# A change to a kernel

A Trainium2 kernel in raw Bass. Each change is traced through the code before it is run; then its result is given, and at the end why.

## The inputs

From the reference program:

~~~python
D_MODEL = 1024
BATCH = 1
SEQ = 256
DEPTH = 1
MLA_HEADS = 8
MLA_NOPE = 64
MLA_ROPE = 32
MLA_V = 64
MLA_QK = MLA_NOPE + MLA_ROPE
MLA_Q_RANK = 256
MLA_KV_RANK = 128
RET_HEADS = 4
RET_DK = 64
RET_DV = 128
CHUNK = 128
Q_BLOCK = 128
D_FF = 4 * D_MODEL
ROPE_BASE = 10000.0
EPS = 1e-5
MLA_WIDTH = MLA_HEADS * MLA_V
RET_WIDTH = RET_HEADS * RET_DV
MIX_WIDTH = MLA_WIDTH + RET_WIDTH
ALPHA = (2.0 * DEPTH) ** 0.25
BETA = (8.0 * DEPTH) ** -0.25
IN_SPLITS = (MLA_Q_RANK, MLA_KV_RANK, MLA_ROPE,
             RET_HEADS * RET_DK, RET_HEADS * RET_DK, RET_WIDTH, RET_WIDTH)
IN_WIDTH = sum(IN_SPLITS)
IN_OFFSETS = tuple(int(v) for v in np.cumsum(IN_SPLITS)[:-1])
N_META = 16
DN_HEADS = 4
DN_HEAD_DIM = 128
DN_WIDTH = DN_HEADS * DN_HEAD_DIM
DN_CONV = 4
DN_CHUNK = 64
SB_HEADS = 8
SB_HEAD_DIM = 64
SB_WIDTH = SB_HEADS * SB_HEAD_DIM
SB_BLOCK = 128
N_BRANCH = 2
IN_COLS = 4 * DN_WIDTH + 2 * DN_HEADS + 3 * SB_WIDTH + N_BRANCH * D_MODEL
COL_DN_V0 = 2 * DN_WIDTH
def setup_inputs(seed=0):
    out = dict(first_inputs(seed))
    for name, value in second_inputs(seed + 1).items():
        if name != "x":
            out[name + "_2"] = value
    return out
def setup_inputs(seed=0):
    import zlib
    import numpy as np
    out = dict(_drawn_inputs(seed))
    spreads = {}
    factors = {'b_ada': 5.507,
     'mla_q_norm': 8.0,
     'w_uq': 5.159,
     'mla_kv_norm': 8.0,
     'ret_gn_g': 8.0,
     'ret_gn_b': 33.669,
     'ln2_b': 2.765,
     'meta_tokens_2': 4.302,
     'b_gate_2': 8.0,
     'dn_a_log_2': 4.862,
     'dn_norm_g_2': 8.0,
     'ln1_b_2': 2.687,
     'router_group_b_2': 28.537,
     'router_expert_b_2': 32.023,
     'ln2_b_2': 2.852}
    for name, (base, spread) in spreads.items():
        noise = np.random.default_rng([zlib.crc32(name.encode()), seed]).standard_normal(out[name].shape)
        drawn = base * np.exp(spread * noise) if base else spread * noise
        out[name] = __import__('jax').numpy.asarray(drawn.astype(out[name].dtype))
    for name, factor in factors.items():
        out[name] = (out[name] * factor).astype(out[name].dtype)
    return out
~~~

## The kernel

This version passes the check below. Parts that the changes do not touch are left out, as marked.

~~~python
from collections import namedtuple
from contextlib import ExitStack
import numpy as np
import concourse.bass as bass
from concourse import mybir
ALU = mybir.AluOpType
ACT = mybir.ActivationFunctionType
AX = mybir.AxisListType.X
F32 = mybir.dt.float32
I32 = mybir.dt.int32
P = 128
DM = 1024
KD = DM // P
T = 2
NT = T * P
EPS = 1e-5
ALPHA = 2.0 ** 0.25
# ... lines 18 to 22 left out
RH, RDK, RDV = 4, 64, 128
# ... lines 24 to 27 left out
META = 16
# ... lines 29 to 35 left out
    at, n = {}, 0
# ... lines 37 to 39 left out
        at[name] = n
# ... lines 41 to 43 left out
AT = chunk_plan()
FIXED = 6
BIG = 2
KNOWN = FIXED + 2
# ... lines 48 to 67 left out
FIXED_END = AT["experts"] + 3 * FIXED // 2 + KNOWN - FIXED
# ... lines 69 to 99 left out
def const_array():
# ... lines 101 to 109 left out
    lg = np.log(1.0 - 2.0 ** (-5.0 - np.arange(RH)))
    sc = RDK ** -0.5
# ... lines 112 to 144 left out
def build(nc, IN, out):
    ctx = ExitStack()
    with ctx:
# ... lines 148 to 161 left out
        S = namedtuple("Semaphores", names)(*[ctx.enter_context(nc.semaphore("s_" + n)) for n in names])
        landed = [S.landed0, S.landed1, S.landed2, S.landed3, S.landed4, S.landed5, S.landed6, S.landed7,
                  S.landed8, S.landed9, S.landed10]
        psum = ctx.enter_context(nc.psum_tensor("psum", [P, 8, 512], F32))
# ... lines 166 to 168 left out
        rowB = sb("rowB", [P, 2, 2, DM])
        gnB = sb("gnB", [P, 2, RH * RDV])
        X = sb("X", [P, T, DM])
        hT = sb("hT", [P, KD, L2])
# ... lines 173 to 182 left out
        def arena(off, *shape):
            n = int(np.prod(shape))
            assert off + n <= SCR, (off, n)
            a = scr[:, off:off + n]
            if len(shape) == 2:
                return a.rearrange("p (a b) -> p a b", b=shape[1])
            if len(shape) == 3:
                return a.rearrange("p (a b c) -> p a b c", b=shape[1], c=shape[2])
            return a
        stat = small[:, 0:24].rearrange("p (t n s) -> p t n s", t=2, s=6)
        mv = small[:, 24:28].rearrange("p (t s) -> p t s", s=2)
# ... lines 194 to 250 left out
        SK = scr[:, 16896:17664].rearrange("p (j n q) -> p j n q", j=2, n=3)
# ... lines 252 to 286 left out
        b_ = lambda n: psum[:, n, :]
# ... lines 288 to 295 left out
        def tr_count(i, t):
            return 2 * (i - 1) + t + 1
# ... lines 298 to 331 left out
        def group_wait(eng, g):
            if ends_chunk(g):
                eng.wait_ge(S.used, GROUPS[g][0] + 1)
            else:
                eng.wait_ge(S.g2_mm, EARLY + sum(not ends_chunk(n) for n in range(g + 1)))
        def tok(t):
            return slice(0, META) if t == 2 else slice(META + t * P, META + (t + 1) * P)
# ... lines 339 to 360 left out
        def zk_at(h):
            return psum[:, ZB[h % 4], 0:384]
        osT = arena(10276 + 5 * 1088, 4, NT)
# ... lines 364 to 369 stand in the diff
        side_before = EARLY - 1 + sum(not ends_chunk(g) for g in range(len(GROUPS)))
        def side_wait(eng, i):
            if i == 0:
                eng.wait_ge(S.g2_mm, EARLY)
            elif i % 4 == 3:
                eng.wait_ge(S.used, AT["dn_z"] + i // 4 + 1)
            else:
                eng.wait_ge(S.g2_mm, side_before + 3 * (i // 4) + i % 4 + 1)
        def pe_side(pe, mm, i, ks=range(KD)):
            n = AT["dn_z"] + i // 4
            if i % 4 == 0:
                landed_wait(pe, n)
            earlier = [j for j in range(i) if SIDE_BANK[j] == SIDE_BANK[i]]
            if earlier:
                pe.wait_ge(S.side_ev, earlier[-1] + 1)
            w = ring_at(n).rearrange("p (k n) -> p k n", k=KD)
            o = psum[:, SIDE_BANK[i], 0:NT]
            for k in ks:
                if i < 4:
                    last = mm(o, hT[:, k, tok(i // 2)], w[:, k, (i % 2) * NT:(i % 2 + 1) * NT],
# ... lines 390 to 393 left out
            if KD - 1 in ks:
                last.then_inc(S.used if i % 4 == 3 else S.g2_mm, 1)
        def act_side(act, i):
# ... lines 397 to 403 left out
            ins.then_inc(S.side_ev, 1)
        def pe_second(pe, mm, transposes, out_proj, raw_transposes, keep_warm):
            tr = nc.tensor.transpose
            landed_wait(pe, AT["sb_qkv"] + 2)
# ... lines 408 to 422 left out
            for g, (n, m, form) in enumerate(GROUPS):
                if g == 0 or ends_chunk(g - 1):
                    landed_wait(pe, n)
# ... lines 426 to 441 left out
                last.then_inc(S.used if ends_chunk(g) else S.g2_mm, 1)
# ... lines 443 to 467 left out
            for t, b in enumerate((3, 7, 4)):
                if t == 0:
                    pe.wait_ge(S.side_ev, 1)
# ... lines 471 to 476 left out
            pe.wait_ge(S.side_ev, 4)
# ... lines 478 to 484 left out
            pe.wait_ge(S.side_ev, 5)
# ... lines 486 to 514 left out
            pe.wait_ge(S.side_ev, 7)
# ... lines 516 to 521 left out
            pe.wait_ge(S.side_ev, 10)
# ... lines 523 to 535 left out
            pe.wait_ge(S.side_ev, 12)
# ... lines 537 to 640 left out
            pe.wait_ge(S.side_ev, 15)
# ... lines 642 to 670 left out
            pe.wait_ge(S.side_ev, 16)
# ... lines 672 to 690 left out
            def branch(i, m, o, src):
# ... lines 692 to 694 left out
                last.then_inc(S.br_mm if m < KD - 1 else S.used, 1)
            def delta_branch(m):
                if m == 0:
                    landed_wait(pe, AT["branch"])
                if m == 1:
                    pe.wait_ge(S.side_ev, N_SIDE)
# ... lines 701 to 713 left out
            pe.wait_ge(S.side_ev, 18)
# ... lines 715 to 735 left out
            landed_wait(pe, AT["branch"] + 1)
            for m in range(KD):
                branch(1, m, psum[:, ZB[m // 2], m % 2 * NT:(m % 2 + 1) * NT], osT)
            pe.wait_ge(S.rt_x, 2)
# ... lines 740 to 746 stand in the diff
            act.wait_ge(S.g2_mm, 1)
            sc.copy(sbv[:, 0, :], b_(6)).then_inc(S.g2_ev, 1)
            act_side(act, 0)
            act.wait_ge(S.in_dn, 48)
# ... lines 751 to 754 left out
            def evac(g):
                group_wait(act, g)
                b = psum[:, g % 4, :]
                if g < 12:
                    ins = sc.copy(raw[:, g, 3:3 + L2], b[:, 0:L2])
                elif g < 20:
                    ins = sc.activation(sbT[:, g - 12, :], b[:, 0:L2], ACT.Copy, scale=SD ** -0.5 if g < 16 else 1.0)
                elif g < 21:
                    ins = sc.copy(sbv[:, 1, :], b)
                else:
                    ins = sc.copy(sbvm[:, :, :].rearrange("p a d -> p (a d)"), b[:, 0:P])
                ins.then_inc(S.g2_ev, 1)
            def norm_roots(first):
                for i in range(first, first + 4):
# ... lines 769 to 807 left out
            sc.copy(M2[0:META, 1024:1088], psum[0:META, 5, 0:64]).then_inc(S.rd_a, 1)
# ... lines 809 to 818 left out
            sc.copy(x8(M6)[HIGH, :, HIGH], two(0)[HIGH, :, HIGH]).then_inc(S.rd_a, 1)
# ... lines 820 to 852 left out
            log_keep(1)
            act_side(act, 19)
            weights(1)
            act.wait_ge(S.side_ev, N_SIDE)
            late = gat[:, RAW_FROM - 4:2 * KD, :]
            sc.activation(late, late, ACT.Sigmoid).then_inc(S.side_ev, 1)
            ln_sqrt(5, 0)
            act.wait_ge(S.xn_tr, tr_count(4, 0))
            for k in range(KD):
# ... lines 862 to 869 stand in the diff
            act_experts(act, link, ln_sqrt)
        def dve_second(dve, v, link, chain, residual, normalise, to_hT, proj_wait):
            for a in (ba, dN, kdN):
# ... lines 873 to 938 left out
            v.tensor_tensor(kdN[0:META, 2, :], psum[0:META, 6, META - 1:64:META], dN[0:META, 2, :],
                            ALU.subtract).then_inc(S.dnp, 1)
# ... lines 941 to 952 left out
            for t in range(3):
                r = slice(0, META) if t == 2 else slice(0, P)
                n = META if t == 2 else P
                src = psum[r, t, :].rearrange("p (h d) -> p h d", d=P)
# ... lines 957 to 986 left out
            for r, n in ((1, 3), (2, 6), (3, 8)):
# ... lines 988 to 990 left out
                if r == 2:
                    dve.wait_ge(S.side_ev, 4)
# ... lines 993 to 1070 left out
            def branch_wait(i, m):
                if m < KD - 1:
                    dve.wait_ge(S.br_mm, i * (KD - 1) + m + 1)
                else:
                    dve.wait_ge(S.used, AT["branch"] + i + 1)
            def delta_branch_out(m):
                branch_wait(0, m)
                v.tensor_tensor(mrg[:, m, :], psum[:, 7 if m % 2 == 0 else 3, 0:NT], gat[:, m, :], ALU.mult)\
# ... lines 1079 to 1087 left out
            dve.wait_ge(S.side_ev, 4 + KD)
# ... lines 1089 to 1093 left out
            z_evac(0)
            delta_branch_out(2)
            keep(1, 3)
            keep(1, 4)
# ... lines 1098 to 1108 stand in the diff
            last.then_inc(S.rt_x, 1)
            dve.wait_ge(S.side_ev, N_SIDE + 1)
            for q in range(4):
                branch_wait(1, 2 * q + 1)
                v.tensor_tensor(mtmp[:, q % 2], b_(ZB[q]).rearrange("p (a b) -> p a b", a=2),
                                gat[:, 8 + 2 * q:10 + 2 * q, :], ALU.mult).then_inc(S.mg, 1)
                dve.wait_ge(S.mg, KD + q + 1)
# ... lines 1116 to 1134 stand in the diff
            link(v.scalar_tensor_tensor(X[:, 1, :], X[:, 1, :], mv[:, 1, 0:1], rowB[:, 0, 0, :], ALU.subtract, ALU.mult))
            dve.wait_ge(S.ln_s, ln_count(5, 1))
            link(v.reciprocal(rstd[:, 1:2], sd[:, 1:2]))
            def shift_rows(half):
                f = slice(half * 512, (half + 1) * 512)
                return v.scalar_tensor_tensor(X[:, 1, f], X[:, 1, f], rstd[:, 1:2], rowB[:, 0, 1, f], ALU.mult, ALU.add)
            shift_rows(0).then_inc(S.xn, 1)
            dve_experts(dve, v, link, chain, shift_rows)
        def pool_tail(pool, link, affine, rows):
            pool.wait_ge(S.on, 1)
            pool.dma_start(Rw, IN["router_w"].rearrange("p (k n) -> p k n", k=KD)).then_inc(S.in_rt, 16)
            pool.dma_start(rb, IN["router_b"].partition_broadcast(P)).then_inc(S.in_rt, 16)
            pool.wait_ge(S.in_rt, 32)
            pool.wait_ge(S.zo, 2)
            nc.gpsimd.tensor_tensor(RwG, Rw, V("g3").unsqueeze(2).broadcast_to([P, KD, 36]), ALU.mult)
            nc.gpsimd.tensor_tensor(RwB, Rw, V("b3").unsqueeze(2).broadcast_to([P, KD, 36]), ALU.mult).then_inc(S.rt_x, 1)
            pool.wait_ge(S.mgd, 4)
            rows(4, 0, S.in_row0)
            pool.dma_start(gain_rows, IN["rows"][5].rearrange("a (b n) -> (a b) n", n=NT)).then_inc(S.in_row1, 16)
            pool.wait_ge(S.in_row0, 48)
            pool.wait_ge(S.xn_tr, tr_count(4, 0))
            link(nc.gpsimd.tensor_tensor(X[:, 0, :], X[:, 0, :], rowB[:, 0, 0, :], ALU.mult))
# ... lines 1157 to 1163 stand in the diff
            pool_experts(pool, link, affine)
        gain_rows = sm2[0:8, 128:128 + NT]
# ... lines 1166 to 1175 stand in the diff
            return arena(off, T, *shape)
        lg = rt(0, NG)
        every = arena(8, T * NG, EG)
        gmx, ohg, gex, gsum = rt(80, 1), rt(84, NG), rt(92, NG), rt(100, 1)
        oh1, oh2, both_oh = (arena(5504 + 64 * n, T * NG, EG) for n in range(3))
        m1, m2, tall = (arena(104 + 8 * n, T * NG, 1) for n in range(3))
# ... lines 1182 to 1220 left out
        yg = rowB[:, 0, 0, :]
# ... lines 1222 to 1224 left out
        first = arena(6688, T, P)
# ... lines 1226 to 1232 left out
        last_row = [arena(n, 512) for n in (0, 512, 1312, 5408)]
        extra_slot = [arena(6944 + CH * n, CH) for n in range(WHOLE - RING)]
        combB = arena(1824, 2, NT)
        eg_s = rowB[:, 0, 0, :].rearrange("p (a b) -> p a b", a=2)
# ... lines 1237 to 1259 stand in the diff
                last = mm(counts, C("ones"), mem[:, t, :], start=(t == 0), stop=(t == T - 1))
            last.then_inc(S.lg_mm, 1)
            mm(psum[:, 5, 0:NE], C("sbmul"), mem[:, 0, :], start=True, stop=True)
            mm(psum[:, 5, NE:2 * NE], C("ones"), mem[:, 0, :], start=True, stop=False)
# ... lines 1264 to 1267 left out
            last.then_inc(S.lg_mm, 1)
            keep_warm(6, 2)
            def rank_products():
                pe.wait_ge(S.cmb, 3)
                mm(psum[0:1, 5, ORDER_AT:ORDER_AT + RANKED], C("num")[0:RANKED, 0:1], at_rank, start=True, stop=True)
                mm(psum[:, 5, RANKS_AT:RANKS_AT + RANKED], C("ones")[0:RANKED, :], rank_diag, start=True, stop=True)\
                    .then_inc(S.lg_mm, 1)
# ... lines 1275 to 1292 left out
        def pe_gathered(pe, mm, keep_warm, rank_products, last_gains):
# ... lines 1294 to 1304 left out
            def next_tokens():
# ... lines 1306 to 1308 left out
                last.then_inc(S.lg_mm, 1)
            def full_table():
# ... lines 1311 to 1313 left out
                last.then_inc(S.lg_mm, 1)
# ... lines 1315 to 1334 left out
            def gate_up(p):
                group = GROUPS_E[p]
                w = P // len(group)
                for e in group:
                    if GATE[e] != LAST_GATES[1]:
                        landed_wait(pe, GATE[e])
# ... lines 1341 to 1347 left out
                for k in range(KD):
                    if p == 0 and k == 4:
                        pe.wait_ge(S.xgv, 1)
                    if p == NP - 1 and k == KD // 2:
                        landed_wait(pe, LAST_GATES[1])
                    for i, e in enumerate(group):
                        last = mm(psum[i * w:(i + 1) * w, 2, :], xg[p % 2][:, k, i * w:(i + 1) * w],
                                  block_of(GATE[e], k), start=(k == 0), stop=(k == KD - 1))
                        if k == KD - 1:
                            last.then_inc(S.used, 1)
                    if p == 0 and k in (0, 1, 3, 5):
                        last.then_inc(S.lg_mm, 1)
# ... lines 1360 to 1389 left out
            def down(p, halves=(0, 1)):
                group = GROUPS_E[p]
                w = P // len(group)
                if p < NP - 1:
                    for e in group[::2]:
                        landed_wait(pe, DOWN[e])
# ... lines 1396 to 1398 left out
                for half in halves:
                    if p == NP - 1:
                        landed_wait(pe, DOWN[group[2 * half]])
                    for f in range(2):
                        for i, e in enumerate(group):
# ... lines 1404 to 1406 left out
                            if half == 1 and f == 1 and e % 2:
                                last.then_inc(S.used, 1)
# ... lines 1409 to 1430 left out
        def pe_dense(pe, mm):
# ... lines 1432 to 1435 left out
            last.then_inc(S.xn_tr, 1)
# ... lines 1437 to 1442 left out
            def down(s):
                e = TURNS[s]
                n = DOWN[e]
                landed_wait(pe, n)
                if e in GROUPS_E[-1]:
                    landed_wait(pe, n + 1 if e in GROUPS_E[-1][:2] else n - 1)
# ... lines 1449 to 1455 left out
                last.then_inc(S.used if e % 2 else S.d_mm, 1)
            def gate_up(s):
                e = TURNS[s]
                n = GATE[e]
                landed_wait(pe, n)
                if n == LAST_GATES[0]:
                    landed_wait(pe, LAST_GATES[1])
# ... lines 1463 to 1467 left out
                for i in range(2):
                    for f in range(2):
                        for k in range(KD):
# ... lines 1471 to 1473 left out
                            if s == 2 and i == f == k == 0:
                                last.then_inc(S.lg_mm, 5)
                last.then_inc(S.used, 1)
# ... lines 1477 to 1499 left out
        def gains_out(act, q):
            act.wait_ge(S.gains, q + 1)
            nc.scalar.copy(last_row[q], b_(3)).then_inc(S.gains_v, 1)
# ... lines 1503 to 1505 left out
        def act_gathered(act):
            def gathered(p):
                act.wait_ge(S.xg, p + 2 if p else 1)
                nc.scalar.copy(xg[p % 2][:, 0:4, :].rearrange("p k n -> p (k n)"), b_(0)).then_inc(S.xgv if p else S.eg, 1)
            gathered(0)
            for p in range(NP):
                act.wait_ge(S.used, GATE[GROUPS_E[p][-1]] + 1)
# ... lines 1513 to 1517 left out
                if p < NP - 1:
                    act.wait_ge(S.used, DOWN[GROUPS_E[p][-1]] + 1)
# ... lines 1520 to 1528 left out
        def act_dense(act):
            act.wait_ge(S.xn_tr, 10)
            nc.scalar.copy(hT[:, :, tok(1)], psum[:, 2:4, :].rearrange("p a (k n) -> p (a k) n", n=P)).then_inc(S.hT, 1)
            act.wait_ge(S.hrow, 32)
            for s, e in enumerate(TURNS):
# ... lines 1534 to 1536 left out
                nc.scalar.copy(combB[:, e % 2, :], psum[:, 2 * (e % 2), 0:NT]).then_inc(S.cB_ev, 1)
                act.wait_ge(S.used, GATE[e] + 1)
                nc.scalar.activation(eg_s[:, e % 2, :], b_(2 * (e % 2)), ACT.Silu).then_inc(S.eg, 1)
            for q in range(4):
                gains_out(act, q)
        def dve_experts(dve, v, link, chain, shift_rows):
# ... lines 1543 to 1550 stand in the diff
            link(v.scalar_tensor_tensor(by_tile[:, 1, :], raw_logits[:, NG:36], rstd[:, 1:2], shift[:, NG:36],
                                        ALU.mult, ALU.add))
            gl = lg[:, :, :]
            def group_choice():
                yield v.tensor_reduce(gmx, gl, AX, ALU.max)
                yield v.tensor_tensor(ohg, gl, gmx.broadcast_to([P, T, NG]), ALU.is_equal)
                yield v.tensor_tensor(ohg, ohg, C("tie", 0, NG).unsqueeze(1).broadcast_to([P, T, NG]), ALU.mult)
                yield v.tensor_reduce(tq, ohg, AX, ALU.max)
                yield v.tensor_tensor(ohg, ohg, tq.broadcast_to([P, T, NG]), ALU.is_equal)
                yield v.tensor_tensor(gex, gl, gmx.broadcast_to([P, T, NG]), ALU.subtract)
            def first_max(x, mx, oh, other):
# ... lines 1562 to 1564 left out
                link(v.tensor_tensor(oh, x, mx.broadcast_to([P, T * NG, EG]), ALU.is_equal))
                next(other, None)
                link(v.tensor_tensor(oh, oh, C("tie", 0, EG).unsqueeze(1).broadcast_to([P, T * NG, EG]), ALU.mult))
# ... lines 1568 to 1570 left out
                link(v.tensor_tensor(oh, oh, tall.broadcast_to([P, T * NG, EG]), ALU.is_equal))
# ... lines 1572 to 1580 left out
            v.tensor_tensor(mem[:, :, :].rearrange("p t (g e) -> p (t g) e", g=NG), both_oh,
                            in_group.broadcast_to([P, T * NG, EG]), ALU.mult).then_inc(S.cmb, 1)
# ... lines 1583 to 1599 left out
            dve.wait_ge(S.lg_mm, 4)
# ... lines 1601 to 1605 left out
            dve.wait_ge(S.lg_mm, 5)
# ... lines 1607 to 1640 left out
            dve.wait_ge(S.lg_mm, 6)
# ... lines 1642 to 1669 left out
            def mean_and_gain(t):
                link(half_stats(t, 1))
                v.bn_aggr(mv[:, t, :], stat[:, t, :, :].rearrange("p n s -> p (n s)")).then_inc(S.ln_v, 1)
                dve.wait_ge(S.ln_v, ln_count(6, t))
# ... lines 1674 to 1702 left out
        def dve_gathered(dve, v, choice_weights):
# ... lines 1704 to 1745 left out
            dve.wait_ge(S.lg_mm, 9)
# ... lines 1747 to 1755 left out
            def picks(p):
                shift = past[:, 12:16]
# ... lines 1758 to 1769 left out
            for p in range(NP):
# ... lines 1771 to 1777 left out
                if p >= 2:
                    dve.wait_ge(S.used, DOWN[GROUPS_E[p - 2][-1]] + 1)
                v.tensor_copy(turned[p % 2], psum[:, 3, 0:256]).then_inc(S.cTv, 1)
                if p == 0:
                    dve.wait_ge(S.lg_mm, 12)
# ... lines 1783 to 1788 left out
                dve.wait_ge(S.used, DOWN[GROUPS_E[p][-1]] + 1)
# ... lines 1790 to 1827 left out
        def pool_dense(pool):
            for s in range(NE):
                pool.wait_ge(S.eu, s + 1)
                pool.wait_ge(S.cB_ev, s + 1)
                if s >= 4:
                    if s % 2:
                        pool.wait_ge(S.used, DOWN[TURNS[s - 4]] + 1)
# ... lines 1835 to 1852 left out
        def ring_at(n):
            assert slots[n] < WHOLE
            return ring[:, slots[n], :] if slots[n] < RING else extra_slot[slots[n] - RING]
# ... lines 1856 to 1878 left out
        def landed_wait(eng, n):
            eng.wait_ge(landed[slots[n]], sum(16 * transfers(m) for m in range(n + 1) if slots[m] == slots[n]))
        @block.sync
        def _(sp):
            sp.dma_start(X[:, :, :], IN["x"].rearrange("(t p) d -> p t d", p=P)).then_inc(S.in_x, 16)
            sp.dma_start(C("ident"), IN["consts"][:, 0:P]).then_inc(S.in_cst, 16)
            sp.dma_start(crow, IN["c_row"]).then_inc(S.in_cst, 16)
            sp.dma_start(col[:, :], IN["cols"]).then_inc(S.in_col, 16)
# ... lines 1887 to 1891 left out
            def pieces():
                a, b = PIECED
                sp.wait_ge(S.perm, 1)
                first_gate, second_gate = expert(gate_of[a]), expert(gate_of[b])
                for i, (lo, hi) in enumerate(SLOT_PIECES):
                    if i < 4:
                        sp.wait_ge(S.lg_mm, (7, 8, 10, 11)[i])
                    else:
                        sp.wait_ge(S.used, AT["experts"] + 2)
# ... lines 1901 to 1903 left out
            def last_downs():
                numbers = [expert(e) for e in GROUPS_E[-1]]
                for half in range(2):
                    for e, number in zip(GROUPS_E[-1], numbers):
                        a = (e % 2) * (CH // 2) + half * (CH // 4)
                        sp.dma_start(ring_at(DOWN[e])[:, a:a + CH // 4],
                                     IN["downs"][bass.ds(number, 1), :, half * (CH // 4):(half + 1) * (CH // 4)])\
                            .then_inc(landed[slots[LAST_DOWN[half]]], 16)
            def last_gates():
                numbers = [expert(gate_of[n]) for n in LAST_GATES]
                for half in range(2):
                    f = slice(half * (CH // 2), (half + 1) * (CH // 2))
                    for n, number in zip(LAST_GATES, numbers):
                        sp.dma_start(ring_at(n)[:, f], IN["gates"][bass.ds(number, 1), :, f])\
                            .then_inc(landed[slots[LAST_GATES[half]]], 16)
            for n in LOADS:
# ... lines 1920 to 1923 left out
                if n == 2:
                    sp.dma_start(metaX, IN["meta"]).then_inc(S.in_meta, 16)
                earlier = [m for m in range(n) if slots[m] == slots[n]]
                if earlier:
                    sp.wait_ge(S.used, earlier[-1] + 1)
                if n == AT["experts"] + RING - 1:
                    sp.wait_ge(S.mgd, 4)
# ... lines 1931 to 1937 stand in the diff
                                sp.wait_ge(S.afv, 1)
                            elif i == 3:
                                sp.wait_ge(S.perm, 1)
                        sp.dma_start(words, IN["stream"][n][:, a * 512:b * 512]).then_inc(landed[slots[n]], 16)
                elif n in LAST_DOWN:
                    if n == LAST_DOWN[-1]:
                        last_downs()
                elif n in LAST_GATES:
                    if n == LAST_GATES[1]:
                        last_gates()
                elif n in gate_of:
                    g = expert(gate_of[n])
                    for words, a, b in parts(n):
                        sp.dma_start(words, IN["gates"][bass.ds(g, 1), :, a * 512:b * 512]).then_inc(landed[slots[n]], 16)
# ... lines 1952 to 1964 left out
            for n in range(2 * T):
                t, f = n // 2, slice(n % 2 * 512, (n % 2 + 1) * 512)
                sp.wait_ge(S.xn, 10 + n + 1)
                sp.dma_start(out[t * P:(t + 1) * P, f], X[:, t, f]).then_inc(S.out_done, 16)
            sp.wait_ge(S.out_done, 16 * 2 * T)
        @block.gpsimd
        def _(pool):
            chain = [0]
            def link(ins):
                chain[0] += 1
                ins.then_inc(S.pool, 1)
                pool.wait_ge(S.pool, chain[0])
            def rows(i, buf, sem):
                pool.dma_start(rowB[:, buf, :, :], IN["rows"][i].partition_broadcast(P)).then_inc(sem, 16)
            pool.dma_start(posi[:, :], IN["pos"]).then_inc(S.in_pos, 16)
            landed_wait(pool, AT["head"])
            pool.dma_start(cst[:, P:], IN["consts"][:, P:]).then_inc(S.in_pos, 16)
            def affine(i, count):
                buf = i % 2
                pool.wait_ge((S.in_row0, S.in_row1)[buf], 16 * (i // 2 + 1))
                pool.wait_ge(S.xn_tr, tr_count(count, 1))
# ... lines 1986 to 1988 left out
                nc.gpsimd.tensor_tensor(X[:, :, :], X[:, :, :], b, ALU.add).then_inc(S.affine, 1)
            pool.wait_ge(S.used, 5)
# ... lines 1991 to 2024 left out
            pool.wait_ge(S.xn_tr, tr_count(2, 1))
# ... lines 2026 to 2037 left out
        def _(pe):
# ... lines 2039 to 2043 left out
            def transposes(i, first=0, end=T):
                for t in range(first, end):
                    if i == 2 and t == 1:
                        ada(10)
                        pe.wait_ge(S.y_read, 1)
                        ada(11, 0, 5)
                    elif i not in (1, 4) and t == 1:
                        keep_warm(4, 3)
                    pe.wait_ge(S.xn, xn_count(i, t))
                    for k in range(KD):
# ... lines 2054 to 2078 stand in the diff
                last.then_inc(S.xn_tr, 1)
            def ada(c, first=0, end=KD):
                n = ada_chunk(c)
                if first == 0:
                    landed_wait(pe, n)
                w = ring_at(n).rearrange("p (k m q j) -> p k q m j", k=KD, m=4, q=4)
                for k in range(first, end):
# ... lines 2086 to 2089 left out
                if end == KD:
                    last.then_inc(S.used, 1)
# ... lines 2092 to 2097 left out
            def proj(k, c, t):
                a, b = PROJ[c]
                return mm(psum[:, 2 * c + t, 0:b - a], hT[:, k, tok(t)], ring_at(AT["head"] + k)[:, 2048 + a:2048 + b],
                          start=(k == 0), stop=(k == KD - 1))
            TAIL = 6
            for k in range(TAIL):
                landed_wait(pe, AT["head"] + k)
# ... lines 2105 to 2108 left out
                last.then_inc(S.used, 1)
            def proj_tail(c):
                for t in range(T):
                    for k in range(TAIL, KD):
                        if c == PROJ_ORDER[0] and t == 0:
                            landed_wait(pe, AT["head"] + k)
                        pe.wait_ge(S.hk, k + 1)
                        last = proj(k, c, t)
                        if c == PROJ_ORDER[-1] and t == 1:
                            last.then_inc(S.used, 1)
# ... lines 2119 to 2262 left out
            for half in range(2):
                landed_wait(pe, AT["w_out"] + half)
# ... lines 2265 to 2272 left out
            w_out(0, 0, b_(4)).then_inc(S.yh, 1)
            pe.wait_ge(S.mod_ev, 6)
            w_out(0, 1, b_(5)).then_inc(S.yh, 1)
            gate_rows(0, 16, 2)
            w_out(1, 0, b_(6)).then_inc(S.used, 1)
            w_out(1, 1, psum[:, 7, 0:256], slice(0, 256))
            transposes(2, 0, 1)
            w_out(1, 1, psum[:, 4, 0:256], slice(256, 512)).then_inc(S.used, 1)
            transposes(2, 1)
            ada(11, 5)
            def ff1(f):
                n = AT["ffn"]
                if f == 0:
                    landed_wait(pe, n)
# ... lines 2287 to 2295 left out
                last.then_inc(S.used if f == 3 else S.ff_mm, 1)
            def first_product(j, i, frees=False):
# ... lines 2298 to 2303 left out
                for k in range(4):
                    last = mm(psum[:, 0, at * P:(at + 1) * P], lhsT[:, k, :], rhs[:, k, :],
                              start=(k == 0), stop=(k == 3))
                    if k == 0 and frees:
                        last.then_inc(S.used, 1)
                return last
            def ff2(j, products):
                n = ff2_chunk(j // 2)
                landed_wait(pe, n)
# ... lines 2313 to 2316 left out
                S1, S2, S3, S4 = SK[:, j % 2, 0, :], SK[:, j % 2, 1, :], SK3[:, j % 8, :], SK[:, j % 2, 2, :]
                T1, T2, T3, T4 = TWK[j % 2][0], TWK[j % 2][1], TK[:, j % 8, 0, :], TK[:, j % 8, 1, :]
                for i in products:
# ... lines 2320 to 2323 left out
                    if j == FT // 2 - 1:
                        last.then_inc(S.yh, 1)
# ... lines 2326 to 2329 left out
            for j in range(FIRST, FT // 2):
# ... lines 2331 to 2333 left out
                landed_wait(pe, ff1_chunk(j // 2))
# ... lines 2335 to 2355 left out
                if j % 2:
                    last.then_inc(S.used, 1)
# ... lines 2358 to 2360 left out
            for i in (7, 4):
                for j in range(8, 16):
# ... lines 2363 to 2365 left out
                    if i == 7 and j == 8:
                        last.then_inc(S.used, 1)
            pe_second(pe, mm, transposes, out_proj, raw_transposes, keep_warm)
        @block.scalar
        def _(act):
            chain = [0]
            def link(ins):
                chain[0] += 1
                ins.then_inc(S.act, 1)
                act.wait_ge(S.act, chain[0])
            def ln_sqrt(i, t):
                act.wait_ge(S.ln_v, ln_count(i, t))
                nc.scalar.activation(sd[:, t:t + 1], mv[:, t, 1:2], ACT.Sqrt, bias=epsc).then_inc(S.ln_s, 1)
            def features(i, t, ks, A1, B1):
                act.wait_ge(S.xn_tr, tr_count(i, t))
# ... lines 2381 to 2394 left out
            for t in range(T):
                act.wait_ge(S.xn_tr, tr_count(1, t))
# ... lines 2397 to 2407 left out
            nc.scalar.activation(sd[0:META, 0:1], mv[0:META, 0, 1:2], ACT.Sqrt, bias=epsc[0:META]).then_inc(S.meta_s, 1)
# ... lines 2409 to 2414 left out
            nc.scalar.copy(rqk[:, 1, :], b_(3)).then_inc(S.pj_ev_a, 1)
# ... lines 2416 to 2516 left out
        def _(dve):
            chain = [0]
            def link(ins):
                chain[0] += 1
                ins.then_inc(S.dve, 1)
                dve.wait_ge(S.dve, chain[0])
# ... lines 2523 to 2528 left out
            def normalise(i, t, rows=None):
                dve.wait_ge(S.ln_s, ln_count(i, t))
                link(v.reciprocal(rstd[:, t:t + 1], sd[:, t:t + 1]))
                if rows is None:
                    v.tensor_scalar(X[:, t, :], X[:, t, :], mv[:, t, 0:1], rstd[:, t:t + 1],
                                    ALU.subtract, ALU.mult).then_inc(S.xn, 1)
                else:
                    link(v.scalar_tensor_tensor(X[:, t, :], X[:, t, :], mv[:, t, 0:1], rows[:, 0, :],
                                                ALU.subtract, ALU.mult))
                    v.scalar_tensor_tensor(X[:, t, :], X[:, t, :], rstd[:, t:t + 1], rows[:, 1, :],
                                           ALU.mult, ALU.add).then_inc(S.xn, 1)
# ... lines 2540 to 2703 left out
            def residual(t, gate, y_wait, alpha=ALPHA):
                for half in range(2):
                    y_wait(t, half)
                    f = slice(half * 512, (half + 1) * 512)
                    y = b_(4 + 2 * t + half)
                    if gate is not None:
                        link(v.tensor_tensor(Sb2[:, t, f], y, gtB[:, gate, f], ALU.mult))
                        y = Sb2[:, t, f]
                    link(v.scalar_tensor_tensor(X[:, t, f], X[:, t, f], alpha, y, ALU.mult, ALU.add))
                    last = v.bn_stats(stat[:, t, half, :], X[:, t, f])
                link(last)
                v.bn_aggr(mv[:, t, :], stat[:, t, :, :].rearrange("p n s -> p (n s)")).then_inc(S.ln_v, 1)
            def proj_wait(name, count):
                def wait(t, half):
                    if t == 0:
                        dve.wait_ge(S.yh, count + half)
                    else:
                        dve.wait_ge(S.used, AT[name] + half + 1)
                return wait
# ... lines 2723 to 2774 left out
            def token_sums(j):
                dve.wait_ge(S.ff_sq, 2 * j + 2 if j < FIRST else 2 * FIRST + j - FIRST + 1)
                (a11, a21), (a12, a22) = [[fTr[:, (2 * j + k) % 16, h * P:(h + 1) * P] for h in range(2)] for k in range(2)]
                S1, S2, S3, S4 = SK[:, j % 2, 0, :], SK[:, j % 2, 1, :], SK3[:, j % 8, :], SK[:, j % 2, 2, :]
# ... lines 2779 to 2952 left out
~~~

## The check

Each version is built for the chip and then run in the instruction-level simulator with its race detector on. The run must end, and the outputs must be finite and agree with the reference within bounds. A version can fail by a data race, a semaphore race, a deadlock, NaN or inf, wrong values, a read of memory that it has not written, or a refusal by the build. The simulator fills memory that was never written with NaN and refuses most reads of bytes that still belong to an earlier tile. The race detector takes semaphore waits and drains, with what follows from them, as order. Queue order serves between TensorE's matmuls and transposes, except in the row-tile case below; on another engine it does not order a compute instruction's write after an earlier compute instruction's read, whatever the distance. It also counts as data races, when nothing orders them, two engines on one PSUM bank and 32-partition quadrant, reads included; two matmuls from different row tiles of one tiling mode into one bank and quadrant; and two Pool instructions in which different Q7 cores both read or both write the same 16 partitions, the cores being counted from each operand's start partition. A wait on an engine's compute instruction covers its earlier compute instructions. Most reads of SBUF or PSUM bytes last written under another tensor's name are refused, padding included.

## Change 1, to the kernel above

~~~diff
--- before.py
+++ after.py
@@ -364,6 +364,12 @@
         gat = rowB[:, :, :, :].rearrange("p a b d -> p (a b d)").rearrange("p (g n) -> p g n", n=NT)
         mrg = arena(0, 8, NT)
         mtmp = arena(12452, 2, 2, NT)
+        TA, TB = arena(2048, 4, 512), arena(4096, 4, 512)
+        S1, S2, S3, S4 = (hT[:, 4 * (n % 2):4 * (n % 2) + 4, META + P * (n // 2):META + P * (n // 2 + 1)] for n in range(4))
+        OUT_BANK = {1: 4, 2: 0, 6: 2, 5: 6, 3: 1, 7: 4, 4: 7}
+        UPPER = 5
+        def w_half(half):
+            return ring_at(AT["w_out2"] + half).rearrange("p (k n) -> p k n", k=KD)
         SIDE_BANK = [7, 2, 0, 1, 5, 6, 3, 7, 6, 7, 6, 7, 6, 7, 6, 7, 3, 7, 3, 3]
         N_SIDE = 4 + 2 * KD
         RAW_FROM = 16
@@ -740,7 +746,7 @@
             pe.wait_ge(S.mg, KD)
             mm(psum[:, 3, 0:72], C("ones"), router_sums.rearrange("p a n -> p (a n)"), start=True, stop=True)\
                 .then_inc(S.lg_mm, 1)
-            out_proj("w_out2", mrg, 5, S.mgd)
+            out_proj()
             pe_experts(pe, mm, raw_transposes, keep_warm)
         def act_second(act, link, ln_sqrt, act_hT):
             sc = nc.scalar
@@ -862,8 +868,8 @@
                 last = sc.activation(hT[:, k, tok(0)], psum[:, k // 4, (k % 4) * P:(k % 4 + 1) * P],
                                      ACT.Identity, bias=V("b3", k, k + 1), scale=V("g3", k, k + 1))
             last.then_inc(S.hT0, 1)
-            for half in range(2):
-                act.wait_ge(S.xn_tr, tr_count(4, 1) + half)
+            for half in (1, 0):
+                act.wait_ge(S.xn_tr, tr_count(4, 1) + 1 - half)
                 sc.copy(hT[:, 4 * half:4 * half + 4, tok(1)], b_(2 + half).rearrange("p (k n) -> p k n", n=P))\
                     .then_inc(S.hT, 1)
             ln_sqrt(5, 1)
@@ -1098,11 +1104,20 @@
             delta_branch_out(3)
             for j in range(4):
                 mask(1, j)
+            for half in range(2):
+                landed_wait(dve, AT["w_out2"] + half)
+            w0, w1 = w_half(0), w_half(1)
+            def first_sum(j):
+                return v.tensor_tensor(TA[:, j, :], w1[:, 2 * j, :], w0[:, 2 * j, :], ALU.subtract)
             delta_branch_out(4)
+            first_sum(0)
             delta_branch_out(5)
+            first_sum(1)
             delta_branch_out(6)
+            first_sum(2)
             z_evac(1)
             delta_branch_out(7)
+            link(first_sum(3))
             dve.wait_ge(S.rt_x, 1)
             for n, rows in enumerate((RwG, RwB)):
                 last = v.tensor_reduce(router_sums[:, n, :], rows.rearrange("p k n -> p n k"), AX, ALU.add)
@@ -1116,19 +1131,64 @@
                 v.tensor_tensor(mrg[:, 2 * q:2 * q + 2, :], mrg[:, 2 * q:2 * q + 2, :], mtmp[:, q % 2],
                                 ALU.add).then_inc(S.mgd, 1)
             dve.wait_ge(S.affine, 3)
-            residual(0, None, proj_wait("w_out2", 10))
-            normalise(5, 0)
+            dve.wait_ge(S.mgd, 4)
+            even, odd = mrg[:, 0::2, :], mrg[:, 1::2, :]
+            link(v.tensor_tensor(S1, even[:, :, P:NT], odd[:, :, P:NT], ALU.add))
+            link(v.tensor_tensor(S2, S1, even[:, :, 0:P], ALU.subtract))
+            def second_sum(j):
+                v.tensor_tensor(TB[:, j, :], w1[:, 2 * j + 1, :], TA[:, j, :], ALU.subtract).then_inc(S.mgd, 1)
+            def with_product(t, half, n, alpha=1.0):
+                f = slice(half * 512, (half + 1) * 512)
+                return v.scalar_tensor_tensor(X[:, t, f], X[:, t, f], alpha, b_(OUT_BANK[n]), ALU.mult, ALU.add)
+            def with_upper(t, half, alpha=ALPHA):
+                f = slice(half * 512, (half + 1) * 512)
+                return v.scalar_tensor_tensor(X[:, t, f], X[:, t, f], alpha, b_(UPPER), ALU.mult, ALU.add)
+            def statistics(t, half):
+                return v.bn_stats(stat[:, t, half, :], X[:, t, half * 512:(half + 1) * 512])
+            def spread_of(t):
+                v.bn_aggr(mv[:, t, :], stat[:, t, :, :].rearrange("p n s -> p (n s)")).then_inc(S.ln_v, 1)
+            second_sum(0)
+            dve.wait_ge(S.yh, 10)
+            with_product(0, 0, 1, ALPHA).then_inc(S.mgd, 1)
+            for j in range(1, 4):
+                second_sum(j)
+            v.tensor_tensor(S4, odd[:, :, 0:P], S2, ALU.subtract).then_inc(S.mgd, 1)
+            v.tensor_tensor(S3, even[:, :, 0:P], even[:, :, P:NT], ALU.subtract).then_inc(S.mgd, 1)
             dve.wait_ge(S.lg_mm, 1)
             v.tensor_scalar(less_mean, psum[:, 3, 0:36], -1.0, None, ALU.mult)
-            link(v.tensor_tensor(shift, psum[:, 3, 36:72], rb, ALU.add))
-            for half in range(2):
-                f = slice(half * 512, (half + 1) * 512)
-                dve.wait_ge(S.used, AT["w_out2"] + half + 1)
-                v.scalar_tensor_tensor(X[:, 1, f], X[:, 1, f], ALPHA, b_(6 + half), ALU.mult, ALU.add).then_inc(S.y_read, 1)
-                dve.wait_ge(S.y_read, half + 2)
-                last = v.bn_stats(stat[:, 1, half, :], X[:, 1, f])
-            link(last)
-            v.bn_aggr(mv[:, 1, :], stat[:, 1, :, :].rearrange("p n s -> p (n s)")).then_inc(S.ln_v, 1)
+            v.tensor_tensor(shift, psum[:, 3, 36:72], rb, ALU.add)
+            dve.wait_ge(S.mgd, 11)
+            dve.wait_ge(S.yh, 11)
+            link(with_product(0, 0, 2))
+            statistics(0, 0)
+            dve.wait_ge(S.yh, 12)
+            v.tensor_tensor(b_(UPPER), b_(OUT_BANK[1]), b_(OUT_BANK[6]), ALU.add).then_inc(S.mgd, 1)
+            for j in range(4):
+                last = v.tensor_tensor(TB[:, j, :], w0[:, 2 * j + 1, :], TB[:, j, :], ALU.subtract)
+            last.then_inc(S.mgd, 1)
+            dve.wait_ge(S.yh, 13)
+            for j in range(4):
+                v.tensor_tensor(TA[:, j, :], w1[:, 2 * j + 1, :], w1[:, 2 * j, :], ALU.subtract).then_inc(S.mgd, 1)
+            dve.wait_ge(S.mgd, 17)
+            link(with_upper(0, 1))
+            link(with_product(0, 1, 5))
+            dve.wait_ge(S.yh, 14)
+            link(with_product(0, 1, 3))
+            link(statistics(0, 1))
+            spread_of(0)
+            with_product(1, 1, 5, ALPHA)
+            normalise(5, 0)
+            dve.wait_ge(S.yh, 15)
+            link(v.tensor_tensor(b_(UPPER), b_(UPPER), b_(OUT_BANK[7]), ALU.add))
+            with_upper(1, 1, 1.0).then_inc(S.y_read, 1)
+            with_upper(1, 0)
+            dve.wait_ge(S.y_read, 2)
+            link(statistics(1, 1))
+            dve.wait_ge(S.yh, 16)
+            with_product(1, 0, 4).then_inc(S.y_read, 1)
+            dve.wait_ge(S.y_read, 3)
+            link(statistics(1, 0))
+            spread_of(1)
             dve.wait_ge(S.ln_v, ln_count(5, 1))
             dve.wait_ge(S.in_row0, 48)
             dve.wait_ge(S.xn_tr, tr_count(4, 1) + 1)
@@ -1157,7 +1217,7 @@
             nc.gpsimd.tensor_tensor(X[:, 0, :], X[:, 0, :], rowB[:, 0, 1, :], ALU.add).then_inc(S.affine, 1)
             pool.wait_ge(S.affine, 4)
             pool.dma_start(hrows[0:P], X[:, 0, :]).then_inc(S.hrow, 16)
-            pool.wait_ge(S.used, AT["w_out2"] + 2)
+            pool.wait_ge(S.lg_mm, 3)
             link(nc.gpsimd.memset(xr[0], 0.0))
             pool.wait_ge(S.afv, 1)
             pool.dma_start(hrows[P:NT], X[:, 1, :]).then_inc(S.hrow, 16)
@@ -1166,10 +1226,10 @@
         lay = gnB[:, :, :].rearrange("p a b -> p (a b)")
         Rw = lay[:, 0:288].rearrange("p (k n) -> p k n", k=KD)
         rb = lay[:, 288:324]
-        RwG, RwB = (arena(4896 + 288 * n, KD, 36) for n in range(2))
-        router_sums = arena(5480, 2, 36)
-        less_mean, shift = arena(5700, 36), arena(5736, 36)
-        raw_logits = arena(5780, 36)
+        RwG, RwB = (arena(6180 + 288 * n, KD, 36) for n in range(2))
+        router_sums = arena(6756, 2, 36)
+        less_mean, shift = arena(6828, 36), arena(6864, 36)
+        raw_logits = arena(6900, 36)
         alpha_i = sm2[:, 0:128]
         NG, EG = 4, NE // 4
         def rt(off, *shape):
@@ -1237,23 +1297,23 @@
         eh_s = eg_s
         hid = arena(4896, 4, 512)
         def pe_experts(pe, mm, raw_transposes, keep_warm):
-            def logits(t, ks):
+            def logits(t, ks, first, final):
                 for k in ks:
                     if t == 0:
-                        last = mm(psum[:, 5, 0:36], hT[:, k, tok(0)], Rw[:, k, :], start=(k == 0), stop=(k == KD - 1))
+                        last = mm(psum[:, 1, 0:36], hT[:, k, tok(0)], Rw[:, k, :], start=(k == first), stop=(k == final))
                     else:
-                        last = mm(psum[:, 4, 0:36], hT[:, k, tok(1)], RwG[:, k, :], start=(k == 0), stop=(k == KD - 1))
-                if KD - 1 in ks:
+                        last = mm(psum[:, 4, 0:36], hT[:, k, tok(1)], RwG[:, k, :], start=(k == first), stop=(k == final))
+                if final in ks:
                     last.then_inc(S.lg_mm, 1)
             pe.wait_ge(S.in_rt, 32)
             pe.wait_ge(S.hT0, 3)
-            logits(0, range(4))
-            raw_transposes(1)
-            logits(0, range(4, KD))
+            logits(0, range(4), 0, 7)
+            raw_transposes(0)
+            logits(0, range(4, KD), 0, 7)
             pe.wait_ge(S.hT, 5)
-            logits(1, range(4))
+            logits(1, range(4, KD), 4, 3)
             pe.wait_ge(S.hT, 6)
-            logits(1, range(4, KD))
+            logits(1, range(4), 4, 3)
             keep_warm(6, 5)
             pe.wait_ge(S.cmb, 1)
             for t in range(T):
@@ -1543,8 +1603,8 @@
             dve.wait_ge(S.lg_mm, 2)
             dve.wait_ge(S.in_rt, 32)
             by_tile = every.rearrange("p (t g) e -> p t (g e)", t=T)
-            v.tensor_tensor(lg[:, 0, :], psum[:, 5, 0:NG], rb[:, 0:NG], ALU.add)
-            v.tensor_tensor(by_tile[:, 0, :], psum[:, 5, NG:36], rb[:, NG:36], ALU.add)
+            v.tensor_tensor(lg[:, 0, :], psum[:, 1, 0:NG], rb[:, 0:NG], ALU.add)
+            v.tensor_tensor(by_tile[:, 0, :], psum[:, 1, NG:36], rb[:, NG:36], ALU.add)
             dve.wait_ge(S.lg_mm, 3)
             link(v.scalar_tensor_tensor(raw_logits, less_mean, mv[:, 1, 0:1], psum[:, 4, 0:36], ALU.mult, ALU.add))
             v.scalar_tensor_tensor(lg[:, 1, :], raw_logits[:, 0:NG], rstd[:, 1:2], shift[:, 0:NG], ALU.mult, ALU.add)
@@ -1931,7 +1991,9 @@
                 if n < FIXED_END:
                     for i, (words, a, b) in enumerate(parts(n)):
                         if n == FIXED_END - 1:
-                            if i == 1:
+                            if i == 0:
+                                sp.wait_ge(S.yh, 16)
+                            elif i == 1:
                                 sp.wait_ge(S.cmb, 1)
                             elif i == 2:
                                 sp.wait_ge(S.affine, 4)
@@ -2054,25 +2116,31 @@
                         last = nc.tensor.transpose(psum[:, 2 * t + k // 4, (k % 4) * P:(k % 4 + 1) * P],
                                                    X[:, t, k * P:(k + 1) * P], C("ident"))
                     last.then_inc(S.xn_tr, 1)
-            def out_proj(name, src, norm, pairs):
+            def out_product(n, left, right, ready=None):
+                for j in range(4):
+                    if ready:
+                        pe.wait_ge(S.mgd, ready[j])
+                    last = mm(b_(OUT_BANK[n]), left(j), right(j), start=(j == 0), stop=(j == 3))
+                    if n == 7 and j < 2:
+                        last.then_inc(S.used, 1)
+                    if n == 4 and j == 0:
+                        transposes(5, 0, 1)
+                    if n == 4 and j == 2:
+                        raw_transposes(1)
+                last.then_inc(S.yh, 1)
+            def out_proj():
                 for half in range(2):
-                    landed_wait(pe, AT[name] + half)
-                for t in range(T):
-                    for half in range(2):
-                        last_one = t == 1 and half == 1
-                        if last_one:
-                            transposes(norm, 0, 1)
-                        w = ring_at(AT[name] + half).rearrange("p (k n) -> p k n", k=KD)
-                        for k in range(KD):
-                            if t == 0 and half == 0 and k % 2 == 0:
-                                pe.wait_ge(pairs, k // 2 + 1)
-                            if last_one and k == 4:
-                                raw_transposes(0)
-                            last = mm(b_(4 + 2 * t + half), src[:, k, t * P:(t + 1) * P], w[:, k, :],
-                                      start=(k == 0), stop=(k == KD - 1))
-                        last.then_inc(S.yh if t == 0 else S.used, 1)
+                    landed_wait(pe, AT["w_out2"] + half)
+                w0, w1 = w_half(0), w_half(1)
+                out_product(1, lambda j: mrg[:, 2 * j, 0:P], lambda j: w0[:, 2 * j, :], (1, 2, 3, 4))
+                out_product(2, lambda j: mrg[:, 2 * j + 1, 0:P], lambda j: w0[:, 2 * j + 1, :])
+                out_product(6, lambda j: S2[:, j, :], lambda j: TB[:, j, :], (5, 7, 8, 9))
+                out_product(5, lambda j: S1[:, j, :], lambda j: TA[:, j, :])
+                out_product(3, lambda j: S4[:, j, :], lambda j: w1[:, 2 * j + 1, :], (10, 10, 10, 10))
+                out_product(7, lambda j: S3[:, j, :], lambda j: TA[:, j, :], (15, 16, 17, 18))
+                out_product(4, lambda j: mrg[:, 2 * j + 1, P:NT], lambda j: TB[:, j, :])
             def raw_transposes(half):
-                pe.wait_ge(S.y_read, half + 2)
+                pe.wait_ge(S.y_read, 3 - half)
                 for k in range(4 * half, 4 * half + 4):
                     last = nc.tensor.transpose(psum[:, 2 + half, (k % 4) * P:(k % 4 + 1) * P],
                                                X[:, 1, k * P:(k + 1) * P], C("ident"))
~~~

### Trace

1. Diff, in order.
 - New names: `TA` words 2048–4096, `TB` 4096–6144, `S1..S4` in `hT`, `OUT_BANK`, `UPPER = 5`, `w_half`.
 - `out_proj()` replaces the eight-k form with seven products.
 - ScalarE copies half 1, then half 0, of raw transposes.
 - VectorE forms weight sums, token sums and combinations, on `mgd`, `yh`, `y_read`, `ln_v`.
 - The Pool memset of `xr[0]` waits on `lg_mm` 3.
 - `RwG`, `RwB`, `router_sums`, `less_mean`, `shift` and `raw_logits` move to 6180–6936.
 - Router logits of tile 0 move from bank 5 to bank 1, and tile 1 sums k 4..7, then 0..3.
 - SP waits `yh` 16 before the first part of chunk `FIXED_END - 1`.
 - The PE side gets `out_product`, and `raw_transposes` waits `3 - half`.

2. Algebra. Let A11, A12 be even and odd k of tokens 0:P, A21, A22 the same of P:NT; B11, B12 = even k of w0, w1; B21, B22 = odd k.
 - TA = B12−B11, and `second_sum` gives TB = B22−TA. Later TB = B21−TB, which is −T4, and TA = B22−B12.
 - S1 = A21+A22, S2 = S1−A11, S4 = A12−S2, S3 = A11−A21.
 - Outputs: C11 = P1+P2; C12 = P1+P6+P5+P3; C22 = P1+P6+P7+P5; C21 = P1+P6+P7+P4, with P4 already negated.
 - The VectorE code adds exactly these, with ALPHA once per quarter of X. Values are right.

3. `yh` counts. The removed `proj_wait("w_out2", 10)` shows that the first product brings `yh` to 10. The order 1, 2, 6, 5, 3, 7, 4 therefore gives 10, 11, 12, 13, 14, 15, 16. VectorE waits 10 (P1), 11 (P2), 12 (P6), 13 before overwriting TA (P5), 14 (P3), 15 (P7), 16 (P4). These match. Overwriting TB after `yh` 12 is safe for P6's reads.

4. Banks. P7 reuses bank 4 after P1. P1's last reader is the `UPPER` add, the 12th `mgd`, and P7 waits for at least 15. `transposes(5, 0, 1)` writes banks 0 and 1 after `xn` of `normalise(5, 0)`, later in VectorE's stream than its reads of P2 and P3. `raw_transposes(1)` writes bank 3 after `y_read` 2, beyond the reads of the router sums. `raw_transposes(0)` writes bank 2 after `y_read` 3, beyond P6's read. Bank 1 logits wait `hT0` 3, after ScalarE has read banks 0 and 1. Tile 1's logits go to bank 4, whose P7 was read before `y_read` 3. Order is closed for all of these.

5. `hT` reuse. S1 and S2 occupy tok(0), S3 and S4 tok(1). ScalarE overwrites tok(0) only after `xn_tr` from transposes issued after P7, so P6 and P5 are done. For tok(1) the raw transposes come later still, past P3 and P7. This closes.

6. Now `mgd`, by hand. Four increments come from the q loop, confirmed by `dve.wait_ge(S.mgd, 4)`.
 - `second_sum(0)`: 5. `with_product(0, 0, 1, ALPHA)`: 6. `second_sum(1..3)`: 7, 8, 9.
 - S4: 10. S3: 11. The following `dve.wait_ge(S.mgd, 11)` agrees.
 - `UPPER` add: 12.
 - TB loop: only `last.then_inc(S.mgd, 1)`, so 13.
 - TA loop, one each: 14, 15, 16, 17. The following `dve.wait_ge(S.mgd, 17)` agrees.

7. PE waits on the same semaphore. P1: (1, 2, 3, 4). P6: (5, 7, 8, 9), exactly the TB pieces. P3: 10, exactly S4. P7: `(15, 16, 17, 18)`. TA j=0 is 14, so each value is one high. Trips: j=0 waits 15, reached; j=1 waits 16, reached; j=2 waits 17, reached; j=3 waits 18.

8. Does anything supply the 18th? After the TA loop VectorE has `with_upper(0, 1)`, product 5, wait `yh` 14 (P3, already issued), product 3, statistics, `spread_of(0)`, `with_product(1, 1, 5, ALPHA)` and `normalise(5, 0)`. These signal the link semaphore, `ln_v` or `xn`, not `mgd`. `normalise` needs ScalarE's `ln_s`, which follows `ln_v`. Then `dve.wait_ge(S.yh, 15)`. `yh` 15 comes from P7's last matmul, behind the wait for 18. PE and VectorE block each other. An unseen incrementer is not indicated: the exact 11 and 17 fit VectorE's own count.

9. Release of the weights. `if n == 7 and j < 2: last.then_inc(S.used, 1)` frees w1 after j=1, which waited only for 16, the TA piece j=2. VectorE's piece j=3 (17) still reads `w1[:, 7, :]` and `w1[:, 6, :]`. If SP reloads that slot on this count, nothing orders its write after that read. The slot plan and hence which chunk follows are left out, so this is a possible data race beside the stall.

10. Operand legality. `v.tensor_tensor(b_(UPPER), b_(OUT_BANK[1]), b_(OUT_BANK[6]), ALU.add)` takes two PSUM tensor inputs, as does the later addition of P7. The Trainium skill's PSUM page allows a VectorE instruction at most one, and says that the chip reads the second as zeros without an error. So the instruction is wrong for silicon. Whether this builder refuses it or the simulator models the zeros is not shown.

11. Arena places. TA and TB end at 6144, below `RwG` at 6180; `raw_logits` ends at 6936, below `extra_slot` at 6944. The delta-rule scratch formerly at 2048–6936 is in omitted lines, so its last readers cannot be checked. The memset now waits `lg_mm` 3, a later PE point than before, and logits do not depend on it.

12. Weighing. The wait for `mgd` 18 is certain on every schedule: only 17 increments exist, and VectorE then waits for the product it blocks. The early release of w1 and the two-PSUM operand are real faults, but their reporting depends on unseen lines or builder behaviour. The forecast is a hang in product 7.

Verdict before the run: it deadlocks (chance of passing: 4 in 100).

### Result

The version was refused by the build.

~~~text
AssertionError: tensor_tensor: in0 and in1 cannot both be in PSUM; an instruction reads at most one non-scalar input from PSUM (copy one to SBUF first)
  line 3018, in kernel: build(nc, IN, out)
  line 2584, in build: @block.vector
  line 2931, in _: dve_second(dve, v, link, chain, residual, normalise, to_hT, proj_wait)
  line 1165, in dve_second: v.tensor_tensor(b_(UPPER), b_(OUT_BANK[1]), b_(OUT_BANK[6]), ALU.add).then_inc(S.mgd, 1)
~~~

## Trying a fix

Step 10 found this fault: line 1165 names the P1 and P6 add, in0 being bank 4 and in1 bank 2. The P7 add repeats it. The sum needs an SBUF home; spent even blocks of `mrg` serve. Steps 7 and 9's waits and release are mended too.

~~~diff
--- before.py
+++ after.py
@@ -368,5 +368,5 @@
         S1, S2, S3, S4 = (hT[:, 4 * (n % 2):4 * (n % 2) + 4, META + P * (n // 2):META + P * (n // 2 + 1)] for n in range(4))
         OUT_BANK = {1: 4, 2: 0, 6: 2, 5: 6, 3: 1, 7: 4, 4: 7}
-        UPPER = 5
+        UPPER = mrg[:, 0:4:2, :]
         def w_half(half):
             return ring_at(AT["w_out2"] + half).rearrange("p (k n) -> p k n", k=KD)
@@ -1141,7 +1141,9 @@
                 f = slice(half * 512, (half + 1) * 512)
                 return v.scalar_tensor_tensor(X[:, t, f], X[:, t, f], alpha, b_(OUT_BANK[n]), ALU.mult, ALU.add)
+            def pair(a):
+                return a.rearrange("p (a b) -> p a b", a=2)
             def with_upper(t, half, alpha=ALPHA):
-                f = slice(half * 512, (half + 1) * 512)
-                return v.scalar_tensor_tensor(X[:, t, f], X[:, t, f], alpha, b_(UPPER), ALU.mult, ALU.add)
+                x = pair(X[:, t, half * 512:(half + 1) * 512])
+                return v.scalar_tensor_tensor(x, x, alpha, UPPER, ALU.mult, ALU.add)
             def statistics(t, half):
                 return v.bn_stats(stat[:, t, half, :], X[:, t, half * 512:(half + 1) * 512])
@@ -1162,6 +1164,7 @@
             link(with_product(0, 0, 2))
             statistics(0, 0)
+            link(v.tensor_copy(UPPER, pair(b_(OUT_BANK[1]))))
             dve.wait_ge(S.yh, 12)
-            v.tensor_tensor(b_(UPPER), b_(OUT_BANK[1]), b_(OUT_BANK[6]), ALU.add).then_inc(S.mgd, 1)
+            v.tensor_tensor(UPPER, UPPER, pair(b_(OUT_BANK[6])), ALU.add).then_inc(S.mgd, 1)
             for j in range(4):
                 last = v.tensor_tensor(TB[:, j, :], w0[:, 2 * j + 1, :], TB[:, j, :], ALU.subtract)
@@ -1180,7 +1183,7 @@
             normalise(5, 0)
             dve.wait_ge(S.yh, 15)
-            link(v.tensor_tensor(b_(UPPER), b_(UPPER), b_(OUT_BANK[7]), ALU.add))
+            link(v.tensor_tensor(UPPER, UPPER, pair(b_(OUT_BANK[7])), ALU.add))
+            with_upper(1, 0)
             with_upper(1, 1, 1.0).then_inc(S.y_read, 1)
-            with_upper(1, 0)
             dve.wait_ge(S.y_read, 2)
             link(statistics(1, 1))
@@ -2122,5 +2125,5 @@
                         pe.wait_ge(S.mgd, ready[j])
                     last = mm(b_(OUT_BANK[n]), left(j), right(j), start=(j == 0), stop=(j == 3))
-                    if n == 7 and j < 2:
+                    if n == 7 and j in (0, 2):
                         last.then_inc(S.used, 1)
                     if n == 4 and j == 0:
@@ -2138,5 +2141,5 @@
                 out_product(5, lambda j: S1[:, j, :], lambda j: TA[:, j, :])
                 out_product(3, lambda j: S4[:, j, :], lambda j: w1[:, 2 * j + 1, :], (10, 10, 10, 10))
-                out_product(7, lambda j: S3[:, j, :], lambda j: TA[:, j, :], (15, 16, 17, 18))
+                out_product(7, lambda j: S3[:, j, :], lambda j: TA[:, j, :], (14, 15, 17, 17))
                 out_product(4, lambda j: mrg[:, 2 * j + 1, P:NT], lambda j: TB[:, j, :])
             def raw_transposes(half):
~~~

Each add now reads one PSUM tensor. `mgd` 11 and `yh` 10 retire the old readers of the borrowed `mrg` blocks; both tile 1 reads of the sum precede `y_read` 2, hence `yh` 16. Product 7 waits for at most 17, and w1 is released after 17. Counts stay whole. The main risk lies in the left-out users of words 2048 to 6936 and in the slot plan, which this refusal hid. Chance of passing: 66 in 100.

The patched version passed the check.

The run confirms that the build accepts both adds and that the whole version passes the check; it was not run on a chip. The patch cures the fault and keeps the seven products. Product 7's j=2 now waits for 17 where its operand needs 16, so that the release of `w1` comes after VectorE's last read of it; releasing `w1` in product 4 would let j=2 wait for 16. The wait, release and read-order edits were not tested alone. By the count, product 7 cannot pass a wait for 18, so with 17 increments that wait had to change; the run does not show that the release and read-order edits were needed.

## Why change 1 failed

The rule that decides is static: a VectorE instruction reads at most one non-scalar input from PSUM, as the build and the Trainium skill's PSUM page both have it. It is tested while `dve_second` emits the instruction, before any semaphore value or schedule matters. Before the change, every printed output-projection sum took `X` from SBUF and at most one tensor from PSUM, so the rule was kept.

On a chip. The build refuses this version, so no program exists and nothing reaches a chip.

The trace in hindsight. Step 10 found the exact instruction and rule, yet closed with "Whether this builder refuses it or the simulator models the zeros is not shown". Step 12 then ranked the hang first. It was assumed that an instruction illegal by its operands would get as far as a run. The operands are static and printed, and the stated check builds each version before simulating it, so an operand refusal comes ahead of any deadlock in the simulator.

The recount in steps 6 to 8 holds: `mgd` reaches 17, while product 7 asks for 18. That hang was not run. The patched version lacks it, with `(14, 15, 17, 17)`. The early release of `w1` in step 9, also not run, is gone too. The first `used` increment, at j=0, frees `w0`, whose VectorE reads end by `mgd` 13. The second moves to j=2, which has waited for 17.

To carry over. When a change adds a VectorE instruction that reads matmul results, resolve each tensor input to SBUF or PSUM; pointer scalars do not count. At most one may be in PSUM. The build refused this `tensor_tensor` with two, and a refusal at build ranks ahead of any hang or race found in the same version.
